# A change to a kernel

A Trainium2 kernel in raw Bass. Each change is traced through the code before it is run; then its result is given, and at the end why.

## The inputs

From the reference program:

~~~python
D_MODEL = 1024
BATCH = 1
SEQ = 256
DEPTH = 2
DEC_BATCH = 1
DEC_SEQ = 32
PAST_LEN = 256
CHUNK = 64
A_CHUNK = 128
A_WIDTH = D_MODEL // 2
A_GROUPS = 4
A_GROUP_DIM = A_WIDTH // A_GROUPS
B_HEAD_DIM = 64
B_HEADS = D_MODEL // 128
B_WIDTH = B_HEADS * B_HEAD_DIM
B_PREV_CHUNKS = 8
B_REACH = B_PREV_CHUNKS * CHUNK
REL_CLIP = 128
C_WIDTH = D_MODEL // 2
CONV_WIDTH = 3
N_BRANCH = 3
BRANCH_WIDTH = D_MODEL // 2
IN_COLS = 2 * A_WIDTH + 3 * B_WIDTH + 3 * C_WIDTH + N_BRANCH * D_MODEL
D_FF = ((8 * D_MODEL // 3 + 255) // 256) * 256
N_EXPERTS = 8
TOP_K = 2
D_FF_EXPERT = 7 * D_MODEL // 2
EPS = 1e-6
NEG_INF = -1e30
kernel_name = 'hybrid_stream_encoder_step'
_drawn_inputs = setup_inputs
def setup_inputs(seed: int = 0) -> dict:
    key = jax.random.key(seed)
    ks = jax.random.split(key, 24)
    nrm = jax.random.normal
    f32 = jnp.float32
    d = D_MODEL
    keep = min(B_REACH, PAST_LEN)
    n_dense = (DEPTH + 1) // 2
    n_moe = DEPTH // 2
    return {
        'x_prompt': nrm(ks[0], (BATCH, SEQ, d), f32),
        'x_sample': nrm(ks[1], (DEC_BATCH, DEC_SEQ, d), f32),
        'cache_attn_k': nrm(ks[2], (DEPTH, DEC_BATCH, keep, B_HEADS, B_HEAD_DIM), f32),
        'cache_attn_v': nrm(ks[3], (DEPTH, DEC_BATCH, keep, B_HEADS, B_HEAD_DIM), f32),
        'state_conv': nrm(ks[4], (DEPTH, DEC_BATCH, CONV_WIDTH - 1, C_WIDTH), f32),
        'norm_mix_g': 1.0 + 0.05 * nrm(ks[5], (DEPTH, d), f32),
        'w_in': nrm(ks[6], (DEPTH, d, IN_COLS), f32) * d ** -0.5,
        'gmlp_norm_g': 1.0 + 0.05 * nrm(ks[7], (DEPTH, A_WIDTH), f32),
        'gmlp_ws': nrm(ks[8], (DEPTH, A_GROUPS, A_CHUNK, A_CHUNK), f32) * (0.5 * A_CHUNK ** -0.5),
        'gmlp_bs': 1.0 + 0.1 * nrm(ks[9], (DEPTH, A_GROUPS, A_CHUNK), f32),
        'attn_rel_bias': 0.5 * nrm(ks[10], (DEPTH, B_HEADS, 2 * REL_CLIP + 1), f32),
        'conv_w': nrm(ks[11], (DEPTH, CONV_WIDTH, C_WIDTH), f32) * CONV_WIDTH ** -0.5,
        'w_branch': nrm(ks[12], (DEPTH, N_BRANCH, BRANCH_WIDTH, d), f32) * BRANCH_WIDTH ** -0.5,
        'w_out': nrm(ks[13], (DEPTH, d, d), f32) * d ** -0.5,
        'norm_ffn_g': 1.0 + 0.05 * nrm(ks[14], (DEPTH, d), f32),
        'ffn_w1': nrm(ks[15], (n_dense, d, D_FF), f32) * d ** -0.5,
        'ffn_w3': nrm(ks[16], (n_dense, d, D_FF), f32) * d ** -0.5,
        'ffn_w2': nrm(ks[17], (n_dense, D_FF, d), f32) * D_FF ** -0.5,
        'moe_router': nrm(ks[18], (n_moe, d, N_EXPERTS), f32) * d ** -0.5,
        'moe_router_b': 0.01 * nrm(ks[19], (n_moe, N_EXPERTS), f32),
        'moe_w1': nrm(ks[20], (n_moe, N_EXPERTS, d, D_FF_EXPERT), f32) * d ** -0.5,
        'moe_w3': nrm(ks[21], (n_moe, N_EXPERTS, d, D_FF_EXPERT), f32) * d ** -0.5,
        'moe_w2': nrm(ks[22], (n_moe, N_EXPERTS, D_FF_EXPERT, d), f32) * D_FF_EXPERT ** -0.5,
        'final_norm_g': 1.0 + 0.05 * nrm(ks[23], (d,), f32),
    }
def setup_inputs(seed=0):
    import zlib
    import numpy as np
    out = dict(_drawn_inputs(seed))
    spreads = {}
    factors = {}
    for name, (base, spread) in spreads.items():
        noise = np.random.default_rng([zlib.crc32(name.encode()), seed]).standard_normal(out[name].shape)
        drawn = base * np.exp(spread * noise) if base else spread * noise
        out[name] = __import__('jax').numpy.asarray(drawn.astype(out[name].dtype))
    for name, factor in factors.items():
        out[name] = (out[name] * factor).astype(out[name].dtype)
    return out
~~~

## The kernel

This version passes the check below. Parts that the changes do not touch are left out, as marked.

~~~python
import numpy as np
import concourse.bass as bass
from concourse import mybir
from contextlib import ExitStack
P = 128
D = 1024
DT = D // P
SEQ, DEC = 256, 32
TOK = SEQ + DEC
TILES = [(0, 128), (128, 128), (256, 32)]
HALF = D // 2
BT = HALF // P
HEADS, DH = 8, 64
CHUNK = 64
# ... lines 15 to 19 left out
EXPERTS = 8
# ... lines 21 to 23 left out
MASKED = -1e30
SCALE = DH ** -0.5
RING = 4
EXPERT_RING = 6
UNIT = 256
KB = UNIT // P
UNITS = FFE // UNIT
# ... lines 31 to 33 left out
CHUNKS = 4
JOB_CHUNKS = 6 * UNITS
JOB_MATRICES = 3 * UNITS
MAX_JOBS = EXPERTS + 4
BIAS_W = 384
# ... lines 39 to 51 left out
def weight_stream():
# ... lines 53 to 59 left out
    return {n: i for i, n in enumerate(names)}
STREAM = weight_stream()
LEAD = len(STREAM)
def slot_of(i):
    return i % RING
def loads_of(i):
    return i // RING + 1
def mixer_groups(l):
# ... lines 68 to 76 stand in the diff
    for b in range(BT):
        g += [("pt", l, 2 * b), ("pt", l, 2 * b + 1), ("pv", l, b)]
    for h in range(2):
        for b in range(3):
            g += [("gate", l, 12 * h + 4 * b + j) for j in range(4)]
# ... lines 82 to 89 left out
UNIT_AT = {"first": 0, "odd": 1, "next": 2, "last": UNITS - 1}
CHUNKS_IN = {"first": 4, "odd": 8, "next": 14, "last": JOB_CHUNKS - 4}
def counted(names):
    return len([n for n in names if n[0] != "ag"])
class Groups:
    def __init__(self):
        self.at, self.total, self.next, self.banks = {}, 0, 0, 8
        self.last = [[] for _ in range(8)]
    def add(self, names):
        for n in names:
            b, self.next = self.next, (self.next + 1) % self.banks
            self.at[n] = (b, self.total, list(self.last[b]))
            self.last[b] = [(n, "same")]
            self.total += counted([n])
    def close_loop(self, names, turns, back, end):
        for b in range(8):
            inside = [n for n in names if self.at[n][0] == b]
            if inside:
                self.at[inside[0]][2].append((inside[-1], back))
                self.last[b] = [(inside[-1], end)]
        self.total += (turns - 1) * counted(names)
        self.next = (self.at[names[-1]][0] + 1) % self.banks
def number_groups():
# ... lines 113 to 122 left out
    g.add([("gather0", h) for h in range(2)])
    start = g.total
    g.add([("ag", "first"), ("tr", "first")])
# ... lines 126 to 128 left out
    g.add([("ag", "last"), ("tr", "last"), ("dwt", 0)] + [("gather", h) for h in range(2)])
    g.add([("scatter", j) for j in range(DT)])
    per_job = g.total - start
    g.close_loop([n for n in g.at if g.at[n][1] >= start], 1, "last_job", "last_job")
    g.total = start
    g.add([("norm", 4)])
    return g.at, counted(turn), per_job
GROUP, PER_TURN, PER_JOB = number_groups()
# ... lines 137 to 144 stand in the diff
            v = self.i * per_turn + v
        return v
    def full(self, name):
        return self.value(GROUP[name][1] + 1, PER_JOB, PER_TURN)
    def chunk(self, c, in_turn):
        return self.value(c + 1, JOB_CHUNKS, 12 if in_turn else 0)
# ... lines 151 to 153 left out
def last_uses():
    uses = []
    for n in STREAM:
        kind = n[0]
        if kind in ("va", "v"):
            uses.append((kind, n[1], n[2], 2))
        elif kind == "branch":
            uses.append(("branch", n[1], n[2], n[3], 3))
        elif kind == "gate":
            b, h, k = n[2] // 4, n[2] // 2 % 2, n[2] % 2
            uses.append(("gate", n[1], 12 * h + 4 * b + 2 * k + 1))
        elif kind in ("w1", "w3", "w2"):
            uses.append({"w1": ("a", ("dense", n[1]), KB - 1), "w3": ("g", ("dense", n[1]), KB - 1),
                         "w2": ("y", ("dense", n[1]), DT - 1)}[kind])
        else:
            uses.append((kind, n[1], 2 * n[2] + 1))
    return uses
LAST_USE = last_uses()
MIXER_SUMS = 2 * DT
def encoder(nc, x_t, vecs, w_in, cache_k_t, cache_v, ws_t, bs, g_v, bias_rev, w_branch, w_out,
# ... lines 174 to 177 left out
    with ctx:
# ... lines 179 to 182 left out
        bias_ext = nc.dram_tensor("bias_ext", [2, P, HEADS * EXT], f32).ap()
# ... lines 184 to 193 left out
        before = sb("before", [P, P])
        slot_id = sb("slot_id", [P, TOK])
        rank = sb("rank", [P, 3, EXPERTS])
# ... lines 197 to 211 left out
        bias = sb("bias", [P, HEADS, BIAS_W])
        bias2 = spare1[:, 1536:2112].rearrange("p (a b) -> p a b", a=2)
        attn = sb("attn", [P, 4416])
        prob = attn[:, 0:3072].rearrange("p (h c) -> p h c", h=HEADS)
        prob2 = attn[:, 3072:3648].rearrange("p (h c) -> p h c", h=2)
        pt = attn[:, 3648:4416].rearrange("p (h c) -> p h c", h=2)
        top = sb("top", [P, 2 * HEADS + 2])
        total = sb("total", [P, 2 * HEADS + 2])
        part = sb("part", [P, 2 * HEADS + 2])
# ... lines 221 to 231 left out
        w_hi = [sb(f"w_hi{i}", [P, CHUNK_W], f32r) for i in range(CHUNKS)]
        w_lo = [sb(f"w_lo{i}", [P, CHUNK_W], f32r) for i in range(CHUNKS)]
        he_hi, he_lo = (sb(n, [P, DT, SLOT], f32r) for n in ("he_hi", "he_lo"))
        hid_hi, hid_lo = (sb(n, [P, KB, SLOT], f32r) for n in ("hid_hi", "hid_lo"))
        rw = sb("rw", [P, DT, EXPERTS])
        rb = sb("rb", [P, EXPERTS])
        place = sb("place", [P, 3, EXPERTS])
        weight = sb("weight", [P, 3, EXPERTS])
        job_expert = sb("job_expert", [1, MAX_JOBS + 1], i32)
        job_base = sb("job_base", [P, MAX_JOBS + 1])
        job_count = sb("job_count", [1, 2], i32)
        starts = sb("starts", [P, EXPERTS + 1])
        job_no = sb("job_no", [P, MAX_JOBS + 1])
        job_hit = sb("job_hit", [P, MAX_JOBS + 1, EXPERTS])
# ... lines 246 to 248 left out
        ext = attn[:, 0:HEADS * EXT].rearrange("p (h c) -> p h c", h=HEADS)
        h_tok = rows_flat[:, 0:3 * D].rearrange("p (n d) -> p n d", n=3)
        bias_flat = bias[:, :, :].rearrange("p a b -> p (a b)")
# ... lines 252 to 288 left out
        bias_loaded = sem("bias_loaded")
        bias2_loaded = sem("bias2_loaded")
        bias_masked = sem("bias_masked")
# ... lines 292 to 297 left out
        top_ready = sem("top_ready")
        exp_ready = sem("exp_ready")
# ... lines 300 to 309 left out
        x_ready = sem("x_ready")
# ... lines 311 to 322 left out
        chunk_used = sem("chunk_used")
        hid_hi_ready = sem("hid_hi_ready")
        jobs_ready = sem("jobs_ready")
# ... lines 326 to 332 left out
        def chunk_at(at, half):
            return at % EXPERT_RING, (2 * at + half) % CHUNKS
        def bank(name, rows=P, cols=TOK, row0=0):
            return psum[row0:row0 + rows, GROUP[name][0], 0:cols]
        def reader(name):
            kind, at = name[0], name[1:]
            if kind in ("a", "g", "y"):
                (_, u), j = at
                n, ready = {"a": (KB, silu_ready), "g": (KB, hid_ready), "y": (DT, sum_ready)}[kind]
                return ready, n * u + j + 1, 0, 0
            if kind in ("ag", "tr"):
                u = at[0]
                per_turn = 4 if u in ("odd", "next") else 0
                return hid_ready, KB * DENSE_UNITS + 2 * UNIT_AT[u] + (1 if kind == "ag" else 2), 2 * UNITS, per_turn
            if kind == "branch":
                l, hf, b, j = at
                return branch_read, 24 * l + 12 * hf + 4 * b + j + 1, 0, 0
            if kind in ("va", "v"):
                l, hf, n = at
                return {"va": vg_ready, "v": v_ready}[kind], 6 * l + 3 * hf + n + 1, 0, 0
            if kind == "htok":
                return htok_ready, 2 * at[0] + at[1] + 1, 0, 0
            if kind == "gather0":
                return he_ready, at[0] + 1, 0, 0
            once = {"gather": (he_ready, 2, 2), "dwt": (spread_t_ready, 1, 0), "scatter": (x_ready, DT, MIXER_SUMS)}
            if kind in once:
                ready, n, base = once[kind]
                return ready, base + at[0] + 1, n, 0
            if kind in ("logits", "counts"):
                return {"logits": logits_read, "counts": count_ready}[kind], 1, 0, 0
            if kind == "norm":
                return rms_ready, at[0] + 1, 0, 0
            ready, per_layer, first = {
                "ua": (u_ready, BT, 0), "q": (qk_ready, 2 * BT, 0), "k": (qk_ready, 2 * BT, BT),
                "s": (score_ready, HEADS + 2, 0), "s2": (score_ready, HEADS + 2, HEADS),
                "cin": (cin_ready, BT, 0), "gc": (gc_read, BT, 0), "gb": (c_ready, BT, 0),
                "mixed": (mixed_read, BT, 0), "gate": (gate_ready, 24, 0), "pt2": (pt2_ready, 2, 0),
                "pt": (pt_ready, HEADS, 0), "pv": (b_ready, BT, 0), "out": (x_ready, DT, 0)}[kind]
            return ready, per_layer * at[0] + first + at[1] + 1, 0, 0
        block = ctx.enter_context(nc.Block())
        @block.sync
        def _(sp):
# ... lines 375 to 380 left out
            def mixer(l):
                for n in mixer_matrices(l):
                    i = STREAM[n]
                    s = slot_of(i)
                    if n[0] == "branch":
                        _, _, half, b = n
                        src = w_branch[l, b, :, half * 512:(half + 1) * 512]
# ... lines 388 to 394 left out
            for u in range(DENSE_UNITS + 1):
                if u < DENSE_UNITS:
                    for k, w in enumerate((w1, w3)):
# ... lines 398 to 411 left out
            def split_before(job, m, turn):
                at = m + JOB_MATRICES - len(EXPERT_STREAM) if m >= TAIL else m
                value = job * JOB_CHUNKS + 2 * (at - EXPERT_RING + 1 + (0 if turn is None else EXPERT_RING))
                sp.wait_ge(split, value if turn is None else turn * (2 * EXPERT_RING) + value)
            def other_matrices(job, e):
                for m in range(EXPERT_RING, TAIL):
                    split_before(job, m, None)
                    expert_matrix(e, m, EXPERT_STREAM[m][1])
                with sp.Fori(0, TURNS - 1) as i:
                    for m in range(HEAD, TAIL):
                        split_before(job, m, i)
                        expert_matrix(e, m, i * 2 + (2 + EXPERT_STREAM[m][1]))
                for m in range(TAIL, len(EXPERT_STREAM)):
                    split_before(job, m, None)
# ... lines 426 to 434 left out
            sp.wait_ge(jobs_ready, 1)
            last_job = sp.value_load(job_count[0:1, 1:2], min_val=EXPERTS - 1, max_val=MAX_JOBS - 1)
            with sp.Fori(0, last_job) as job:
                e = sp.value_load(job_expert[0:1, bass.ds(job, 1)], min_val=0, max_val=EXPERTS - 1)
                other_matrices(job, e)
                e_next = sp.value_load(job_expert[0:1, bass.ds(job + 1, 1)], min_val=0, max_val=EXPERTS - 1)
                for m in range(EXPERT_RING):
                    sp.wait_ge(split, job * JOB_CHUNKS + (JOB_CHUNKS + 2 * (m - EXPERT_RING + 1)))
                    expert_matrix(e_next, m, EXPERT_STREAM[m][1])
            e = sp.value_load(job_expert[0:1, bass.ds(last_job, 1)], min_val=0, max_val=EXPERTS - 1)
            other_matrices(last_job, e)
        @block.gpsimd
        def _(pool):
# ... lines 448 to 450 left out
            nc.gpsimd.iota(slot_id[:, :], pattern=[[1, TOK]], base=0, channel_multiplier=0,
                           allow_small_or_imprecise_dtypes=True).then_inc(made, 1)
            nc.gpsimd.iota(job_no[:, :], pattern=[[1, MAX_JOBS + 1]], base=0, channel_multiplier=0,
                           allow_small_or_imprecise_dtypes=True).then_inc(made, 1)
            nc.gpsimd.iota(rank[:, :, :], pattern=[[0, 3], [-1, EXPERTS]], base=EXPERTS, channel_multiplier=0,
                           allow_small_or_imprecise_dtypes=True).then_inc(made, 1)
            pool.wait_ge(pool_step, 3)
            nc.gpsimd.affine_select(out=ident[:, :], in_=ident[:, :], compare_op=ALU.not_equal, fill=1.0,
                                    base=0, pattern=[[-1, P]], channel_multiplier=1).then_inc(made, 1)
            nc.gpsimd.affine_select(out=before[:, :], in_=before[:, :], compare_op=ALU.is_gt, fill=0.0,
                                    base=0, pattern=[[1, P]], channel_multiplier=-1).then_inc(made, 1)
# ... lines 462 to 471 left out
            def bias_rows():
                for l in range(2):
                    if l:
                        pool.wait_ge(ext_stored, 16 * l)
                    pool.dma_start(ext[:, :, EXT // 2 - 1:EXT - 1],
                                   bias_rev[l:l + 1, :, 0:TAB - 1].broadcast_to([P, HEADS, TAB - 1]),
# ... lines 478 to 480 left out
            def bias_tiles(l):
                row = HEADS * EXT
                pool.dma_start(bias[:, :, :], bass.AP(bias_ext.tensor, bias_ext[l].offset + 127,
                                                      [[row - 1, P], [EXT, HEADS], [1, BIAS_W]])
                               ).then_inc(bias_loaded, 16)
# ... lines 486 to 497 left out
            pool.dma_start(rb[:, :], router_b.broadcast_to([P, EXPERTS])).then_inc(layer_in[5], 16)
# ... lines 499 to 521 left out
        def _(act):
            turns = Turns()
# ... lines 524 to 527 left out
            def squares(n):
# ... lines 529 to 531 left out
                for k in range(DT):
                    if n == 0:
                        act.wait_ge(x_in[k // 4], 16)
                    if n in (1, 3):
                        act.wait_ge(x_ready, DT * (n // 2) + k + 1)
# ... lines 537 to 546 stand in the diff
                nc.scalar.activation(dst, bank(name, rows, cols), func, scale=scale).then_inc(done, 1)
            for l in range(2):
                squares(NORM_OF_LAYER[l])
                root(NORM_OF_LAYER[l])
# ... lines 551 to 568 stand in the diff
                    for n, (t0, rows) in enumerate(TILES):
                        evacuate(("va", l, hf, n), vg[0:rows, n, hf * 256:(hf + 1) * 256], rows, 256, vg_ready,
                                 ACT.Gelu_apprx_tanh)
                act.wait_ge(vg_ready, 6 * (l + 1))
                for n, (t0, rows) in enumerate(TILES):
                    spare, at = GELU_BUFS[n]
                    nc.scalar.activation(spare[0:rows, at:at + 2, 0:256], vg[0:rows, n, :].rearrange("p (a b) -> p a b", a=2),
                                         ACT.Square, accum_out=vsq[0:rows, n:n + 1]).then_inc(vsq_ready, 1)
                act.wait_ge(vsq_ready, 3 * (l + 1))
# ... lines 578 to 583 stand in the diff
                    evacuate(("cin", l, j), z[:, j, 2:2 + TOK], P, TOK, cin_ready)
                for r in range(2):
                    act.wait_ge(bank_full, turns.full(("pt2", l, r)))
                    src = bank(("pt2", l, r), P, 384).rearrange("p (a b) -> p a b", a=3)
                    nc.scalar.activation(pt2[:, r, 0:2, :], src[:, 0:2, :], ACT.Copy)
                    nc.scalar.activation(pt2[0:DEC, r, 2, :], src[0:DEC, 2, :], ACT.Copy).then_inc(pt2_ready, 1)
                for hd in range(HEADS):
                    if hd >= 2:
                        act.wait_ge(bank_full, turns.full(("pv", l, hd // 2 - 1)))
                    evacuate(("pt", l, hd), pt[:, hd % 2, :], P, 384, pt_ready)
# ... lines 594 to 604 left out
                            evacuate(("a", ("dense", u), b), silu[:, KB * (u % 2) + b, :], P, TOK, silu_ready, ACT.Silu)
            act.wait_ge(gap_ready, 1)
            nc.scalar.activation(rs[:, 5, :], rs[:, 4, :], ACT.Exp).then_inc(gap_exp, 1)
            for n, (t0, rows) in enumerate(TILES):
                for hf in range(2):
# ... lines 610 to 622 stand in the diff
                _, value, per_job, per_turn = reader(("ag", u))
                act.wait_ge(hid_ready, turns.value(value - 1, per_job, per_turn))
                act.wait_ge(chunk_used, turns.chunk(CHUNKS_IN[u], u in ("odd", "next")))
                nc.scalar.activation(e_silu, bank(("ag", u), P, UNIT), ACT.Silu).then_inc(silu_ready, 1)
            def hid_high(u):
# ... lines 628 to 640 stand in the diff
                hid_high("first")
                with act.Fori(0, TURNS) as i:
                    turns.i = i
                    for first, u in ((4, "odd"), (7, "next")):
                        round_chunk(first, 0, True)
                        round_chunk(first, 1, True)
                        round_chunk(first + 1, 0, True)
                        silu_unit(u)
                        round_chunk(first + 1, 1, True)
                        if u == "odd":
                            round_chunk(first + 2, 0, True)
                            round_chunk(first + 2, 1, True)
                            hid_high(u)
                    round_chunk(9, 0, True)
                    round_chunk(9, 1, True)
                    hid_high("next")
                    turns.i = None
                round_chunk(JOB_MATRICES - 2, 0)
                round_chunk(JOB_MATRICES - 2, 1)
                round_chunk(JOB_MATRICES - 1, 0)
# ... lines 661 to 673 stand in the diff
        def _(dve):
            turns = Turns()
            steps = [0]
            def done(ins):
# ... lines 678 to 681 left out
            def full(name):
                dve.wait_ge(bank_full, turns.full(name))
# ... lines 684 to 691 left out
            def hidden(u, parity):
                for b in range(KB):
                    name = ("g", u, b)
                    full(name)
                    ready, count, per_job, per_turn = reader(("a", u, b))
                    dve.wait_ge(ready, turns.value(count, per_job, per_turn))
                    nc.vector.tensor_tensor(hid[:, KB * parity + b, :], silu[:, KB * parity + b, :], bank(name),
                                            ALU.mult).then_inc(hid_ready, 1)
            def sums(u, dst):
                for j in range(DT):
                    name = ("y", u, j)
                    full(name)
                    ready, count, per_job, per_turn = reader(name)
                    if j == 0 and u != ("dense", 0):
                        dve.wait_ge(ready, turns.value(count - 1, per_job, per_turn))
# ... lines 707 to 716 left out
            def extend_rows(l):
                dve.wait_ge(ext_loaded, 16 * (l + 1))
                done(nc.vector.tensor_copy(ext[:, :, 0:EXT // 2 - 1], ext[:, :, EXT // 2 - 1:EXT // 2].broadcast_to([P, HEADS, EXT // 2 - 1])))
                settle()
                nc.vector.memset(ext[:, :, EXT - 1:EXT], 0.0).then_inc(ext_ready, 1)
            dve.wait_ge(vec_in, 16)
            dve.wait_ge(made, 5)
            for l in range(2):
                norm(NORM_OF_LAYER[l], VEC_MIX + DT * l, h_ready)
# ... lines 726 to 737 stand in the diff
                    p = bank(("s", l, hd), P, 384)
                    nc.vector.scalar_tensor_tensor(out=prob[:, hd, 0:128], in0=p[:, 0:128], scalar=SCALE,
                                                   in1=bias[:, hd, 256:384], op0=ALU.mult, op1=ALU.add)
                    ins = nc.vector.scalar_tensor_tensor(out=prob[:, hd, 128:384], in0=p[:, 128:384], scalar=SCALE,
                                                         in1=bias[:, hd, 128:384], op0=ALU.mult, op1=ALU.add)
                    ins.then_inc(score_ready, 1)
                    dve.wait_ge(score_ready, 10 * l + hd + 1)
                    nc.vector.tensor_reduce(top[:, 2 * hd:2 * hd + 1], prob[:, hd, 0:128], AX.X, ALU.max, negate=True)
                    nc.vector.tensor_reduce(top[:, 2 * hd + 1:2 * hd + 2], prob[:, hd, 128:384], AX.X, ALU.max,
                                            negate=True).then_inc(top_ready, 1)
                dve.wait_ge(bias2_loaded, 16 * 8 * (l + 1))
                for r in range(2):
                    full(("s2", l, r))
                    ins = nc.vector.scalar_tensor_tensor(out=prob2[:, r, :], in0=bank(("s2", l, r)), scalar=SCALE,
# ... lines 752 to 754 left out
                nc.vector.tensor_reduce(top[:, 16:18], prob2[:, :, :], AX.X, ALU.max, negate=True).then_inc(top_ready, 1)
                dve.wait_ge(layer_in[0], 16 * (l + 1))
                nc.vector.memset(wst[CHUNK:P, :, 0:CHUNK], 0.0).then_inc(mix_masked, 1)
                dve.wait_ge(vrms_ready, 3 * (l + 1))
                for n, (t0, rows) in enumerate(TILES):
# ... lines 760 to 762 left out
                for n, (t0, rows) in enumerate(TILES):
# ... lines 764 to 804 left out
                for hd in range(HEADS):
                    dve.wait_ge(exp_ready, 9 * l + hd + 1)
                    done(nc.vector.reciprocal(part[:, 2 * hd:2 * hd + 2], total[:, 2 * hd:2 * hd + 2]))
                dve.wait_ge(exp_ready, 9 * l + 9)
                done(nc.vector.reciprocal(part[:, 16:18], total[:, 16:18]))
                settle()
                for r in range(2):
                    ins = nc.vector.tensor_scalar(prob2[:, r, :], prob2[:, r, :], part[:, 16 + r:17 + r], None, ALU.mult)
                ins.then_inc(prob_ready, 1)
                for hd in range(HEADS):
                    for t, (c0, c1) in enumerate(((0, 128), (128, 384))):
                        ins = nc.vector.tensor_scalar(prob[:, hd, c0:c1], prob[:, hd, c0:c1],
                                                      part[:, 2 * hd + t:2 * hd + t + 1], None, ALU.mult)
# ... lines 818 to 839 left out
                for j in range(DT):
# ... lines 841 to 843 left out
                    ins.then_inc(x_ready, 1)
                dve.wait_ge(x_ready, DT * (l + 1))
# ... lines 846 to 854 left out
            def wide(a):
                return rs[:, a, :].rearrange("p (n o) -> p n o", o=1).broadcast_to([P, 3, EXPERTS])
# ... lines 857 to 862 left out
            done(nc.vector.tensor_tensor(rt[:, LG, 0:2], p[:, 0:2, :], rb1.broadcast_to([P, 2, EXPERTS]), ALU.add))
# ... lines 864 to 885 left out
            valid3 = valid[:, :].rearrange("p (n o) -> p n o", o=1).broadcast_to([P, 3, EXPERTS])
# ... lines 887 to 913 left out
            for e in range(EXPERTS):
                done(nc.vector.tensor_tensor(starts[:, e + 1:e + 2], starts[:, e:e + 1], rt[:, TILES_OVER, 2, e:e + 1], ALU.add))
                settle()
            slots = [P, MAX_JOBS + 1, EXPERTS]
            starts_wide = starts[:, 0:EXPERTS].rearrange("p (o e) -> p o e", o=1).broadcast_to(slots)
# ... lines 919 to 924 left out
            done(nc.vector.tensor_copy(job_count[0:1, 0:1], starts[0:1, EXPERTS:EXPERTS + 1]))
            done(nc.vector.tensor_scalar(job_count[0:1, 1:2], starts[0:1, EXPERTS:EXPERTS + 1], -1.0, None, ALU.add))
# ... lines 927 to 932 left out
            nc.vector.tensor_scalar(job_base[:, :], job_base[:, :], float(SLOT), None, ALU.mult).then_inc(jobs_ready, 1)
            dve.wait_ge(jobs_ready, 1)
            def hot_rows(dst, job, e):
                for n, (t0, rows) in enumerate(TILES):
                    nc.vector.tensor_scalar(dst[0:rows, n, :], slot_id[0:rows, 0:SLOT], job_base[0:rows, bass.ds(job, 1)],
                                            place[0:rows, n, bass.ds(e, 1)], ALU.add, ALU.is_equal).then_inc(spread_ready, 1)
            def low_chunk(at, half, in_turn=False):
                s, buf = chunk_at(at, half)
                dve.wait_ge(rounded, turns.value(2 * at + half + 1, JOB_CHUNKS, 12 if in_turn else 0))
                nc.vector.tensor_tensor(w_lo[buf][:, :], expert_ring[s][:, half * CHUNK_W:(half + 1) * CHUNK_W],
                                        w_hi[buf][:, :].bitcast(f32), ALU.subtract).then_inc(split, 1)
            def silu_times_g(u):
                dve.wait_ge(silu_ready, turns.value(KB * DENSE_UNITS + UNIT_AT[u] + 1, UNITS, 2 if u in ("odd", "next") else 0))
                nc.vector.tensor_tensor(e_hid, e_silu, psum[:, GROUP[("ag", u)][0], UNIT:2 * UNIT], ALU.mult).then_inc(hid_ready, 1)
            def hid_low(u):
                dve.wait_ge(hid_hi_ready, turns.value(UNIT_AT[u] + 1, UNITS, 2 if u in ("odd", "next") else 0))
                nc.vector.tensor_tensor(hid_lo[:, :, :].rearrange("p a b -> p (a b)"), bank(("tr", u), P, KB * SLOT),
                                        hid_hi[:, :, :].bitcast(f32).rearrange("p a b -> p (a b)"), ALU.subtract).then_inc(hid_ready, 1)
            def gathered_low(name, value):
                dve.wait_ge(he_hi_ready, value)
                tiles = slice(4 * name[1], 4 * name[1] + 4)
                nc.vector.tensor_tensor(he_lo[:, tiles, :].rearrange("p a b -> p (a b)"), bank(name, P, 512),
# ... lines 955 to 970 stand in the diff
                hid_low("first")
                hot_rows(spread, job + 1, e_next)
                hot_rows(wspread, job, e)
                dve.wait_ge(spread_ready, job * 9 + 9)
                for n, (t0, rows) in enumerate(TILES):
                    nc.vector.tensor_scalar(wspread[0:rows, n, :], wspread[0:rows, n, :], weight[0:rows, n, bass.ds(e, 1)],
                                            None, ALU.mult).then_inc(spread_ready, 1)
                with dve.Fori(0, TURNS) as i:
                    turns.i = i
                    for first, u in ((4, "odd"), (7, "next")):
                        low_chunk(first, 0, True)
                        low_chunk(first, 1, True)
                        low_chunk(first + 1, 0, True)
                        silu_times_g(u)
                        low_chunk(first + 1, 1, True)
                        if u == "odd":
                            low_chunk(first + 2, 0, True)
                            low_chunk(first + 2, 1, True)
                            hid_low(u)
                    low_chunk(9, 0, True)
                    low_chunk(9, 1, True)
                    hid_low("next")
                    turns.i = None
                low_chunk(JOB_MATRICES - 2, 0)
                low_chunk(JOB_MATRICES - 2, 1)
                low_chunk(JOB_MATRICES - 1, 0)
# ... lines 997 to 1012 stand in the diff
            turns = Turns()
            def take(name):
                for n, when in GROUP[name][2]:
                    ready, value, per_job, per_turn = reader(n)
                    if when == "last_turn":
                        value -= per_turn
                    if when == "end_of_turns":
                        value += (TURNS - 1) * per_turn
                    if when == "last_job":
                        value -= per_job
                    pe.wait_ge(ready, turns.value(value, per_job, 0 if when == "end_of_turns" else per_turn))
# ... lines 1024 to 1047 left out
            def rows_of(seg, l):
                for hf in range(2):
# ... lines 1050 to 1052 left out
                    for n, (t0, rows) in enumerate(TILES):
# ... lines 1054 to 1058 left out
            def scores(l):
                pe.wait_ge(qk_ready, 8 * (l + 1))
                pe.wait_ge(layer_in[3], 16 * (l + 1))
                for hd in range(HEADS):
                    r0, j = DH * (hd % 2), hd // 2
                    q, k = q_t[r0:r0 + DH, j, :], key_t[r0:r0 + DH, j, :]
                    take(("s", l, hd))
                    p = bank(("s", l, hd), P, 384)
                    nc.tensor.matmul(p[:, 0:128], q[:, 0:128], k[:, 0:128], start=True, stop=True)
                    give(nc.tensor.matmul(p[:, 128:384], q[:, 128:256], k[:, 0:256], start=True, stop=True))
                for r in range(2):
                    take(("s2", l, r))
                    for j in range(4):
                        p = bank(("s2", l, r), DEC, TOK, 32 * j)
                        q = q_t[DH * r:DH * r + DH, j, SEQ:TOK]
                        nc.tensor.matmul(p[:, 0:PAST], q, ck_t[DH * r:DH * r + DH, j, :], start=True, stop=True,
                                         tile_position=(DH * r, 32 * j))
                        ins = nc.tensor.matmul(p[:, PAST:TOK], q, key_t[DH * r:DH * r + DH, j, SEQ:TOK], start=True, stop=True,
                                               tile_position=(DH * r, 32 * j))
                    give(ins)
            def mixed(l):
                pe.wait_ge(vn_ready, 3 * (l + 1))
                pe.wait_ge(mix_masked, l + 1)
                for j in range(BT):
                    take(("mixed", l, j))
                    for n, (t0, rows) in enumerate(TILES):
# ... lines 1085 to 1087 left out
            def attention(l):
                pe.wait_ge(prob_ready, 9 * l + 1)
                for r in range(2):
                    take(("pt2", l, r))
                    for n, rows in enumerate((P, P, DEC)):
                        ins = nc.tensor.transpose(bank(("pt2", l, r), rows, 384)[:, n * P:(n + 1) * P],
                                                  prob2[:, r, n * P:n * P + rows], ident[:, :])
                    give(ins)
                for b in range(BT):
                    for hd in (2 * b, 2 * b + 1):
                        pe.wait_ge(prob_ready, 9 * l + hd + 2)
                        take(("pt", l, hd))
                        p = bank(("pt", l, hd), P, 384)
                        for n in range(3):
                            ins = nc.tensor.transpose(p[:, n * P:(n + 1) * P], prob[:, hd, n * P:(n + 1) * P], ident[:, :])
# ... lines 1103 to 1108 left out
                    for hd in (2 * b, 2 * b + 1):
                        pe.wait_ge(pt_ready, 8 * l + hd + 1)
                        p = bank(("pv", l, b), DH, TOK, DH * (hd % 2))
                        t, c = pt[:, hd % 2, :], slice(DH * hd, DH * hd + DH)
# ... lines 1113 to 1115 left out
                        r, j = hd % 2, hd // 2
# ... lines 1117 to 1121 left out
            def branches(l):
                for hf in range(2):
                    for b, (src, ready) in enumerate(((a_t, a_ready), (b_t, b_ready), (c_t, c_ready))):
# ... lines 1125 to 1174 left out
            pe.wait_ge(zeroed, 3)
            pe.wait_ge(made, 5)
            for l in range(2):
                mean(NORM_OF_LAYER[l])
# ... lines 1179 to 1187 stand in the diff
                mixed(l)
                attention(l)
                branches(l)
                project_out(l)
# ... lines 1192 to 1207 left out
            for n, (t0, rows) in enumerate(TILES):
# ... lines 1209 to 1224 left out
            for n, (t0, rows) in enumerate(TILES):
                for hf in range(2):
                    take(("htok", n, hf))
                    for k in range(4):
                        ins = nc.tensor.transpose(bank(("htok", n, hf), rows, 512)[:, k * P:(k + 1) * P],
                                                  h[:, 4 * hf + k, t0:t0 + rows], ident[:, :])
# ... lines 1231 to 1240 stand in the diff
                                                   spread[0:rows, n, :], start=(n == 0), stop=(n == 2))
                            if kind == "gather0" and hf + j + n == 0:
                                ins.then_inc(chunk_used, 1)
                    give(ins)
            def split_chunk(at, half, in_turn):
                c = 2 * at + half
                pe.wait_ge(split, turns.value(c + 1, JOB_CHUNKS, 12 if in_turn else 0))
                return w_hi[c % CHUNKS], w_lo[c % CHUNKS]
            def unit_rows(u, at):
                in_turn = u in ("odd", "next")
                take(("ag", u))
                out = bank(("ag", u), P, 2 * UNIT)
                for m in range(2):
                    p = out[:, m * UNIT:(m + 1) * UNIT]
                    for half in range(2):
                        hi, lo = split_chunk(at + m, half, in_turn)
                        for q in range(4):
                            k = 4 * half + q
# ... lines 1259 to 1262 left out
                        ins.then_inc(chunk_used, 1)
            def transpose_hidden(u):
                take(("tr", u))
                _, value, per_job, per_turn = reader(("ag", u))
                pe.wait_ge(hid_ready, turns.value(value, per_job, per_turn))
# ... lines 1268 to 1270 left out
            def unit_down(u, at):
                _, value, per_job, per_turn = reader(("tr", u))
                if (u, at) == ("next", JOB_MATRICES - 2):
                    value += (TURNS - 1) * per_turn
                before_turn = u == "next" and at == 4
                in_turn = at in (4, 7)
                pe.wait_ge(hid_ready, turns.value(value - (per_turn if before_turn else 0), per_job, per_turn if in_turn else 0))
                for b in range(KB):
                    hi, lo = split_chunk(at, b, in_turn)
                    last = u == "last" and b == KB - 1
                    for h_part, w_part in ((hid_hi, hi), (hid_hi, lo), (hid_lo, hi)):
                        for hf in range(2):
                            ins = nc.tensor.matmul(psum[:, 6 + hf, :], h_part[:, b, :], w_part[:, hf * 512:(hf + 1) * 512],
                                                   start=False, stop=(last and h_part is hid_lo))
                    ins.then_inc(chunk_used, 1)
# ... lines 1286 to 1294 stand in the diff
                unit_rows("first", 0)
                transpose_hidden("first")
                with pe.Fori(0, TURNS) as i:
                    turns.i = i
# ... lines 1299 to 1304 left out
                    turns.i = None
                unit_rows("last", JOB_MATRICES - 4)
                unit_down("next", JOB_MATRICES - 2)
                transpose_hidden("last")
                unit_down("last", JOB_MATRICES - 1)
                pe.wait_ge(spread_ready, job * 9 + 12)
                take(("dwt", 0))
# ... lines 1312 to 1325 stand in the diff
    from concourse.bass_utils import run_bass_kernel_spmd as _run
    a = {k: np.asarray(v) for k, v in inputs.items()}
    def columns(v):
        return v.reshape(-1, P).T
# ... lines 1330 to 1353 left out
    for name, v in arrays.items():
        v = np.ascontiguousarray(v)
        feed[f"in_{name}"] = v
        args[name] = nc.dram_tensor(f"in_{name}", v.shape, mybir.dt.from_np(v.dtype), kind="ExternalInput").ap()
    for name, shape in outs.items():
        args[name] = nc.dram_tensor(f"out_{name}", shape, mybir.dt.float32, kind="ExternalOutput").ap()
# ... lines 1360 to 1363 left out
    k5, v5 = (t.reshape(2, 1, TOK, HEADS, DH) for t in (kt, vr))
# ... lines 1365 to 1367 left out
~~~

## The check

Each version is built for the chip and then run in the instruction-level simulator with its race detector on. The run must end, and the outputs must be finite and agree with the reference within bounds. A version can fail by a data race, a semaphore race, a deadlock, NaN or inf, wrong values, a read of memory that it has not written, or a refusal by the build. The simulator fills memory that was never written with NaN and refuses most reads of bytes that still belong to an earlier tile.

## Change 1, to the kernel above

~~~diff
--- before.py
+++ after.py
@@ -68,9 +68,9 @@
     g = [("norm", 2 * l)]
     g += [("q", l, j) for j in range(BT)] + [("k", l, j) for j in range(BT)]
     g += [("v", l, h, n) for h in range(2) for n in range(3)]
-    g += [("s", l, h) for h in range(HEADS)] + [("s2", l, r) for r in range(2)]
     g += [("ua", l, j) for j in range(BT)]
     g += [("va", l, h, n) for h in range(2) for n in range(3)]
+    g += [("s", l, h) for h in range(HEADS)] + [("s2", l, r) for r in range(2)]
     g += [(s, l, j) for s in ("cin", "gc", "gb") for j in range(BT)]
     g += [("mixed", l, j) for j in range(BT)]
     g += [("pt2", l, r) for r in range(2)]
@@ -137,8 +137,9 @@
 class Turns:
     def __init__(self):
         self.job = self.i = None
+        self.ahead = False
     def value(self, base, per_job, per_turn=0):
-        v = base
+        v = base + (per_job if self.ahead else 0)
         if self.job is not None and per_job:
             v = self.job * per_job + v
         if self.i is not None and per_turn:
@@ -537,10 +538,12 @@
                     elif n == 2:
                         act.wait_ge(sum_ready, DT * (DENSE_UNITS - 1) + k + 1)
                     elif n == 4:
-                        act.wait_ge(x_ready, turns.job * DT + (MIXER_SUMS - DT + k + 1))
+                        act.wait_ge(x_ready, turns.job * DT + (MIXER_SUMS + k + 1))
                     nc.scalar.activation(sq[:, k, :], x[:, k, :], ACT.Square).then_inc(squared, 1)
             def root(n):
+                turns.ahead = n == 4
                 act.wait_ge(bank_full, turns.full(("norm", n)))
+                turns.ahead = False
                 nc.scalar.activation(rms[:, :], bank(("norm", n)), ACT.Sqrt, bias=eps[:, 0:1]).then_inc(rms_ready, 1)
             def evacuate(name, dst, rows, cols, done, func=ACT.Copy, scale=1.0):
                 act.wait_ge(bank_full, turns.full(name))
@@ -551,18 +554,6 @@
                 for hf in range(2):
                     for n, (t0, rows) in enumerate(TILES):
                         evacuate(("v", l, hf, n), v_tok[0:rows, n, hf * 256:(hf + 1) * 256], rows, 256, v_ready)
-                for hd in range(HEADS):
-                    act.wait_ge(top_ready, 9 * l + hd + 1)
-                    for t, (c0, c1) in enumerate(((0, 128), (128, 384))):
-                        ins = nc.scalar.activation(prob[:, hd, c0:c1], prob[:, hd, c0:c1], ACT.Exp,
-                                                   bias=top[:, 2 * hd + t:2 * hd + t + 1],
-                                                   accum_out=total[:, 2 * hd + t:2 * hd + t + 1])
-                    ins.then_inc(exp_ready, 1)
-                act.wait_ge(top_ready, 9 * l + 9)
-                for r in range(2):
-                    ins = nc.scalar.activation(prob2[:, r, :], prob2[:, r, :], ACT.Exp,
-                                               bias=top[:, 16 + r:17 + r], accum_out=total[:, 16 + r:17 + r])
-                ins.then_inc(exp_ready, 1)
                 for j in range(BT):
                     evacuate(("ua", l, j), a_t[:, j, :], P, TOK, u_ready, ACT.Gelu_apprx_tanh)
                 for hf in range(2):
@@ -578,6 +569,18 @@
                 for n, (t0, rows) in enumerate(TILES):
                     nc.scalar.activation(vrs[0:rows, n:n + 1], vsq[0:rows, n:n + 1], ACT.Sqrt, scale=1.0 / HALF,
                                          bias=eps[0:rows, 0:1]).then_inc(vrms_ready, 1)
+                for hd in range(HEADS):
+                    act.wait_ge(top_ready, 9 * l + hd + 1)
+                    for t, (c0, c1) in enumerate(((0, 128), (128, 384))):
+                        ins = nc.scalar.activation(prob[:, hd, c0:c1], prob[:, hd, c0:c1], ACT.Exp,
+                                                   bias=top[:, 2 * hd + t:2 * hd + t + 1],
+                                                   accum_out=total[:, 2 * hd + t:2 * hd + t + 1])
+                    ins.then_inc(exp_ready, 1)
+                act.wait_ge(top_ready, 9 * l + 9)
+                for r in range(2):
+                    ins = nc.scalar.activation(prob2[:, r, :], prob2[:, r, :], ACT.Exp,
+                                               bias=top[:, 16 + r:17 + r], accum_out=total[:, 16 + r:17 + r])
+                ins.then_inc(exp_ready, 1)
                 if l:
                     act.wait_ge(state_stored, 32)
                 for j in range(BT):
@@ -610,13 +613,12 @@
                     evacuate(("htok", n, hf), h_tok[0:rows, n, hf * 512:(hf + 1) * 512], rows, 512, htok_ready)
             def gathered(kind, hf):
                 evacuate((kind, hf), he_hi[:, 4 * hf:4 * hf + 4, :].rearrange("p a b -> p (a b)"), P, 512, he_hi_ready)
-            for hf in range(2):
-                gathered("gather0", hf)
             def round_chunk(at, half, in_turn=False):
                 s, buf = chunk_at(at, half)
                 act.wait_ge(slot_loaded[s], turns.value(16 * (slot_before[s] + at // EXPERT_RING + 1),
                                                         16 * JOB_MATRICES // EXPERT_RING, 16 if in_turn else 0))
-                act.wait_ge(chunk_used, turns.value(max(2 * at + half + 2 - CHUNKS, 1), JOB_CHUNKS, 12 if in_turn else 0))
+                act.wait_ge(chunk_used, turns.value(2 * at + half + 2 - CHUNKS if turns.ahead else max(2 * at + half + 2 - CHUNKS, 1),
+                                                    JOB_CHUNKS, 12 if in_turn else 0))
                 nc.scalar.activation(w_hi[buf][:, :], expert_ring[s][:, half * CHUNK_W:(half + 1) * CHUNK_W],
                                      ACT.Copy).then_inc(rounded, 1)
             def silu_unit(u):
@@ -628,13 +630,14 @@
                 act.wait_ge(bank_full, turns.full(("tr", u)))
                 nc.scalar.activation(hid_hi[:, :, :].rearrange("p a b -> p (a b)"), bank(("tr", u), P, KB * SLOT),
                                      ACT.Copy).then_inc(hid_hi_ready, 1)
-            act.wait_ge(jobs_ready, 1)
-            jobs = act.value_load(job_count[0:1, 0:1], min_val=EXPERTS, max_val=MAX_JOBS)
-            with act.Fori(0, jobs) as job:
-                turns.job = job
-                for at in (0, 1, 2):
-                    round_chunk(at, 0)
-                    round_chunk(at, 1)
+            def next_chunks(first, end):
+                turns.ahead = True
+                for c in range(first, end):
+                    round_chunk(c // 2, c % 2)
+                turns.ahead = False
+            def job_units(job, is_last):
+                round_chunk(2, 0)
+                round_chunk(2, 1)
                 round_chunk(3, 0)
                 silu_unit("first")
                 round_chunk(3, 1)
@@ -661,13 +664,26 @@
                 silu_unit("last")
                 round_chunk(JOB_MATRICES - 1, 1)
                 hid_high("last")
+                if not is_last:
+                    next_chunks(0, 3)
                 act.wait_ge(chunk_used, job * JOB_CHUNKS + (JOB_CHUNKS + 1))
                 for hf in range(2):
                     nc.scalar.activation(y_tok[:, hf * 512:(hf + 1) * 512], psum[:, 6 + hf, :], ACT.Copy).then_inc(ytok_ready, 1)
-                for hf in range(2):
-                    gathered("gather", hf)
-                turns.job = None
-            turns.job = jobs
+                if not is_last:
+                    next_chunks(3, 4)
+                    for hf in range(2):
+                        gathered("gather", hf)
+            for c in range(4):
+                round_chunk(c // 2, c % 2)
+            for hf in range(2):
+                gathered("gather0", hf)
+            act.wait_ge(jobs_ready, 1)
+            last_job = act.value_load(job_count[0:1, 1:2], min_val=EXPERTS - 1, max_val=MAX_JOBS - 1)
+            with act.Fori(0, last_job) as job:
+                turns.job = job
+                job_units(job, False)
+            turns.job = last_job
+            job_units(last_job, True)
             squares(4)
             root(4)
         @block.vector
@@ -726,12 +742,12 @@
                 if l == 0:
                     for layer in range(2):
                         extend_rows(layer)
-                dve.wait_ge(bias_loaded, 16 * (l + 1))
-                nc.vector.memset(bias[0:CHUNK, :, 256 + CHUNK:BIAS_W], MASKED).then_inc(bias_masked, 1)
                 for s, dst in (("q", q_t), ("k", key_t)):
                     for j in range(BT):
                         full((s, l, j))
                         nc.vector.tensor_copy(dst[:, j, :], bank((s, l, j))).then_inc(qk_ready, 1)
+                dve.wait_ge(bias_loaded, 16 * (l + 1))
+                nc.vector.memset(bias[0:CHUNK, :, 256 + CHUNK:BIAS_W], MASKED).then_inc(bias_masked, 1)
                 dve.wait_ge(bias_masked, l + 1)
                 for hd in range(HEADS):
                     full(("s", l, hd))
@@ -955,16 +971,16 @@
                                         he_hi[:, tiles, :].bitcast(f32).rearrange("p a b -> p (a b)"), ALU.subtract
                                         ).then_inc(he_ready, 1)
             hot_rows(spread, 0, 0)
-            for hf in range(2):
-                gathered_low(("gather0", hf), hf + 1)
-            jobs = dve.value_load(job_count[0:1, 0:1], min_val=EXPERTS, max_val=MAX_JOBS)
-            with dve.Fori(0, jobs) as job:
-                turns.job = job
+            def next_chunks(first, end):
+                turns.ahead = True
+                for c in range(first, end):
+                    low_chunk(c // 2, c % 2)
+                turns.ahead = False
+            def job_units(job, is_last):
                 e = dve.value_load(job_expert[0:1, bass.ds(job, 1)], min_val=0, max_val=EXPERTS - 1)
                 e_next = dve.value_load(job_expert[0:1, bass.ds(job + 1, 1)], min_val=0, max_val=EXPERTS - 1)
-                for at in (0, 1, 2):
-                    low_chunk(at, 0)
-                    low_chunk(at, 1)
+                low_chunk(2, 0)
+                low_chunk(2, 1)
                 low_chunk(3, 0)
                 silu_times_g("first")
                 low_chunk(3, 1)
@@ -997,16 +1013,29 @@
                 silu_times_g("last")
                 low_chunk(JOB_MATRICES - 1, 1)
                 hid_low("last")
+                if not is_last:
+                    next_chunks(0, 3)
                 full(("dwt", 0))
                 nc.vector.tensor_copy(wspread_t, bank(("dwt", 0))).then_inc(spread_t_ready, 1)
-                for hf in range(2):
-                    gathered_low(("gather", hf), job * 2 + (hf + 3))
+                if not is_last:
+                    next_chunks(3, 4)
+                    for hf in range(2):
+                        gathered_low(("gather", hf), job * 2 + (hf + 3))
                 dve.wait_ge(x_ready, job * DT + MIXER_SUMS)
                 for j in range(DT):
                     full(("scatter", j))
                     nc.vector.tensor_tensor(x[:, j, :], x[:, j, :], bank(("scatter", j)), ALU.add).then_inc(x_ready, 1)
-                turns.job = None
-            dve.wait_ge(x_ready, jobs * DT + MIXER_SUMS)
+            for c in range(4):
+                low_chunk(c // 2, c % 2)
+            for hf in range(2):
+                gathered_low(("gather0", hf), hf + 1)
+            last_job = dve.value_load(job_count[0:1, 1:2], min_val=EXPERTS - 1, max_val=MAX_JOBS - 1)
+            with dve.Fori(0, last_job) as job:
+                turns.job = job
+                job_units(job, False)
+            turns.job = last_job
+            job_units(last_job, True)
+            dve.wait_ge(x_ready, last_job * DT + (MIXER_SUMS + DT))
             norm(4, VEC_FIN, y_out)
         @block.tensor
         def _(pe):
@@ -1179,9 +1208,9 @@
                 features("q", l)
                 features("k", l)
                 rows_of("v", l)
-                scores(l)
                 features("ua", l)
                 rows_of("va", l)
+                scores(l)
                 features("cin", l)
                 features("gc", l)
                 features("gb", l)
@@ -1231,10 +1260,10 @@
                     give(ins)
             pe.wait_ge(htok_ready, 6)
             pe.wait_ge(count_ready, 1)
-            def gather(kind):
+            def gather(kind, tiles=4):
                 for hf in range(2):
                     take((kind, hf))
-                    for j in range(4):
+                    for j in range(tiles):
                         at = (4 * hf + j) * P
                         for n, (t0, rows) in enumerate(TILES):
                             ins = nc.tensor.matmul(bank((kind, hf), P, 512)[:, j * P:(j + 1) * P], h_tok[0:rows, n, at:at + P],
@@ -1286,9 +1315,8 @@
             pe.wait_ge(spread_ready, 3)
             gather("gather0")
             pe.wait_ge(jobs_ready, 1)
-            jobs = pe.value_load(job_count[0:1, 0:1], min_val=EXPERTS, max_val=MAX_JOBS)
-            with pe.Fori(0, jobs) as job:
-                turns.job = job
+            last_job = pe.value_load(job_count[0:1, 1:2], min_val=EXPERTS - 1, max_val=MAX_JOBS - 1)
+            def job_units(job, is_last):
                 pe.wait_ge(he_ready, job * 2 + 2)
                 for hf in range(2):
                     nc.tensor.matmul(psum[:, 6 + hf, :], zero_row[:, 0:P], zero_row, start=True, stop=False)
@@ -1312,14 +1340,18 @@
                 for n, (t0, rows) in enumerate(TILES):
                     ins = nc.tensor.transpose(bank(("dwt", 0))[:, t0:t0 + rows], wspread[0:rows, n, :], ident[0:rows, 0:rows])
                 give(ins)
-                gather("gather")
+                gather("gather", 1 if is_last else 4)
                 pe.wait_ge(ytok_ready, job * 2 + 2)
                 pe.wait_ge(spread_t_ready, job + 1)
                 for j in range(DT):
                     take(("scatter", j))
                     give(nc.tensor.matmul(bank(("scatter", j)), y_tok[:, j * P:(j + 1) * P], wspread_t, start=True, stop=True))
-                turns.job = None
-            turns.job = jobs
+            with pe.Fori(0, last_job) as job:
+                turns.job = job
+                job_units(job, False)
+            turns.job = last_job
+            job_units(last_job, True)
+            turns.ahead = True
             mean(4)
 def kernel(**inputs):
     import concourse.bacc as _bacc
~~~

### Trace

1. Hunks in order.
 - `mixer_groups`: the "s"/"s2" groups move behind "ua"/"va", so PSUM banks and `bank_full` numbers shift.
 - `Turns`: a new `ahead` flag adds one `per_job`.
 - `squares`/`root`: the n == 4 counts are rewritten for `last_job`.
 - ACT mixer: the Exp block on `prob`/`prob2` moves behind the vg squares.
 - ACT experts: the "gather0" evacuation moves, `round_chunk` gets an ahead branch, and `next_chunks` and `job_units` are new; the last job is peeled.
 - DVE mixer: the `bias` memset moves behind the q/k copies.
 - DVE experts: same peel and `next_chunks`; `gathered_low` for "gather" is skipped in the last job.
 - PE: `scores(l)` moves behind va; `gather` gets `tiles`; the last job is peeled with `gather("gather", 1 if is_last else 4)`; `ahead` is set for `mean(4)`.

2. Mixer group order. PE now runs q, k, v, ua, va, s, s2, cin, which is the new list order. With ua at 0..3, va at 4..9 and s at 10..17, s0 reuses the bank of ua2 on eight banks; its reader is `u_ready`, raised by ACT before the Exp block. ua0 reuses the bank of k2, read by DVE through `qk_ready`. cin0 reuses the bank of s2 in list terms ("s", l, 2), read by DVE through `score_ready`. No cycle in these.

3. Engine order in the mixer. DVE copies q and k, masks `bias`, does the scores, then waits `vrms_ready`. ACT raises `vrms_ready` before it waits `top_ready`. DVE raises `top_ready` before it waits `vrms_ready`. Neither blocks the other. The `bias` memset still precedes its readers by `dve.wait_ge(bias_masked, l + 1)`.

4. Does the Square scratch hit `bias2`? Formerly ACT's `act.wait_ge(top_ready, 9 * l + 9)` stood before `nc.scalar.activation(spare[0:rows, at:at + 2, 0:256], ...)`, so `bias2` was dead by then. That order is gone. `bias2` is `spare1[:, 1536:2112]`; `GELU_BUFS` and the placement of `vg` are in lines left out. Nothing printed shows an overlap, so this remains a possibility only.

5. Chunk counts, with FFE = 3584: UNITS 14, JOB_MATRICES 42, JOB_CHUNKS 84. Before the loop ACT rounds c = 0..3 on `chunk_used` 1, which PE raises at its first "gather0" matmul. That matmul needs `htok_ready` and `spread_ready` 3, raised by ACT and DVE earlier in their programs. The slots are loaded by Sync; the initial loads are in lines left out, but Sync's loop starts at `m = EXPERT_RING`, consistent with the first six being loaded ahead.

6. Chunks rounded ahead. c = 0 waits `chunk_used` job*84 + 82, that is the initial 1 plus chunks 0..80. Buffer 0 was last held by chunk 80, so the count is exact. c = 2 waits 84 (chunk 82 used) and c = 3 waits 85 (chunk 83 used). DVE waits `rounded` job*84 + 84 + c + 1, which matches ACT's order. `slot_loaded` goes up by 16*7 per job, and Sync's reload of m = 0 waits `split` job*84 + 74, which covers chunks 72 and 73 of matrix 36 in slot 0. m = 1 waits 76. No wait here depends on an ahead chunk itself.

7. Tail of a middle job. ACT does c = 0..2, waits job*84 + 85, copies `y_tok`, does c = 3, then evacuates "gather". DVE does c = 0..2, copies dwt, does c = 3, then `gathered_low`. PE finishes `unit_down("last")`, does dwt, does gather, then waits `ytok_ready` and `spread_t_ready`. ACT's y copies need only PE's down products; DVE's dwt copy needs only PE's transposes. This proceeds, and `he_ready` rises by 2.

8. The last job. What happens to the PSUM banks of its "gather" groups? PE still calls `gather("gather", 1)`, so `take` and `give` run and `bank_full` stays in step. On ACT, `gathered("gather", hf)` sits under `if not is_last`; on DVE, `gathered_low(("gather", hf), ...)` too. The printed increment of `he_ready` is the `.then_inc(he_ready, 1)` in `gathered_low`. Its total: 2 from "gather0", then 2 for each of the `last_job` looped jobs, so 2 + 2*last_job.

9. Who waits on that reader? `number_groups` adds `[("gather", h) for h in range(2)]` and directly after `[("scatter", j) for j in range(DT)]`, eight groups. `Groups.add` hands banks round robin, `(self.next + 1) % self.banks`, with at most 8 banks, and records `list(self.last[b])` for each. The two gathers and eight scatters are ten consecutive groups, so some scatter must land on gather 0's bank.
 - With 8 banks it is scatter 6.
 - If the left-out lines reduce the count to 6, which the fixed `psum[:, 6 + hf, :]` accumulators suggest, it is scatter 4.
 - Either way its list holds `(("gather", 0), "same")`, as `self.last[b] = [(n, "same")]` was set by the gather.
 `close_loop` appends only to the first group of each bank inside the loop and does not remove that entry.

10. The value of the wait. `reader(("gather", 0))` gives `(he_ready, 2 + 0 + 1, 2, 0)`: value 3, per_job 2. `take` with "same" changes nothing, and `turns.ahead` is still False on PE. So PE waits `he_ready >= 2*last_job + 3` with `turns.job = last_job`. With last_job = 7 the wait is for 17; the count stops at 16. In the looped jobs the same wait is met: job 0 needs 3 and gets 3, then 4; a middle job 3 needs 9 and gets 9.

11. Can anything else lift `he_ready`? The wait `pe.wait_ge(he_ready, job * 2 + 2)` at each job's start fits exactly two per job, and `reader` for "gather0" gives 1 and 2, so no spare increment fits the passing counts. DVE in the last job goes on to `full(("scatter", j))`, and waits there for PE's scatter. PE waits on DVE's missing increment, ACT waits in `squares(4)` for `x_ready`. All three stop.

12. The remaining counts. `squares(4)` wants last_job*8 + 16 + k + 1, the last job's sums, and `norm` on DVE is behind last_job*8 + 24; both are right in themselves. `root` and `mean(4)` with `ahead` land on the count formerly written with `jobs`. They are never reached.

13. Weighing. The possible overlap of step 4 would show earlier, in layer 0, but rests on unseen buffers. Steps 8 to 11 follow on every schedule, for any legal number of banks and jobs: the peeled last job drops the reader of "gather" while a scatter group still waits for that reader. The forecast is a hang in the last expert job, with PE stopped in `take(("scatter", j))`.

Verdict before the run: it deadlocks (chance of passing: 4 in 100).

### Result

The version deadlocked.

~~~text
DeadlockException: Deadlock detected!
simulate(): machine quiescent with 11 timeline(s) still parked — deadlock:
  The program has branches, so an instruction said to be still to come may never run.
  Core 0: PE is stuck at I-7321 (Matmult, kernel.py:1348): he_ready (Sem170) is 16 and must be >= 17. Everything found on this core that adds to it has run; DVE I-3119 (TensorTensor, kernel.py:970) is the last in program order.
  Core 0: PL is stuck at I-703 (DMACopy, kernel.py:516): y_out (Sem178) is 0 and must be >= 8. DVE I-3451 (TensorScalarPtr, kernel.py:705) would add 1, but comes 10 instructions after I-3432, where DVE is stuck; 7 more instructions would add to it.
  Core 0: ACT is stuck at I-1717 (Activation, kernel.py:542): x_ready (Sem160) is 76 and must be >= 77. DVE I-3432 (TensorTensor, kernel.py:1027) would add 1, but DVE is stuck at it; 3 more instructions would add to it.
  Core 0: DVE is stuck at I-3432 (TensorTensor, kernel.py:1027): bank_full (Sem106) is 582 and must be >= 583. PE I-7321 (Matmult, kernel.py:1348) would add 1, but PE is stuck at it; 4 more instructions would add to it.
  Core 0: SP is stuck at I-7365 (EventSemaphore, just after kernel.py:411): barrier_Pool_Activation_PE_DVE_SP_release (Sem97) is 0 and must be >= 1. PL I-7368 (EventSemaphore) w
~~~

## Trying a fix

Step 10 of the trace found this wait: PE needs `he_ready` 17 and gets 16, with last_job = 7. DVE's `x_ready` 76 is 16 + 56 + 4, so the group is scatter 4, the six-bank case of step 9. The wait needs dropping where "gather" is unread.

~~~diff
--- before.py
+++ after.py
@@ -1041,6 +1041,8 @@
         def _(pe):
             turns = Turns()
-            def take(name):
+            def take(name, gather_unread=False):
                 for n, when in GROUP[name][2]:
+                    if gather_unread and n[0] == "gather":
+                        continue
                     ready, value, per_job, per_turn = reader(n)
                     if when == "last_turn":
@@ -1345,5 +1347,5 @@
                 pe.wait_ge(spread_t_ready, job + 1)
                 for j in range(DT):
-                    take(("scatter", j))
+                    take(("scatter", j), is_last)
                     give(nc.tensor.matmul(bank(("scatter", j)), y_tok[:, j * P:(j + 1) * P], wspread_t, start=True, stop=True))
             with pe.Fori(0, last_job) as job:
~~~

Scatters 4 and 5 of the last job skip only waits for absent readers. PE alone wrote those banks since their earlier readers, whom the gathers awaited, so PE's queue order covers the overwrite, and `bank_full` keeps its numbering. Looped jobs keep every wait. The remaining risk is a fault after the hang, in `mean(4)` with `ahead` or the unseen final norm; the printed counts agree. Chance of passing: 86 in 100.

The patched version passed the check.

The run confirms that the last job ends without the two `he_ready` increments and that the check finds no fault later; the patched version was not run on a chip. The patch cures the fault: nobody reads the "gather" results of the last job, so the skipped waits protected nothing. It gives up none of the change's skipped work. PE's shortened "gather" still runs unread and keeps the `bank_full` numbering. That scatter 5 also skips rests on the six-bank count, in left-out lines.

## Why change 1 failed

The rule is in the code: a group that reuses a bank waits in `take` for its predecessor's reader, and `reader` computes that count as if the reader ran in every job. A job that drops the reader must therefore also drop or recount the wait, or raise the count in another way. The original kernel made both `gathered` and `gathered_low` calls in every turn of its loop, which kept the count in step.

The failing version would hang a chip too (not run): the count cannot reach the awaited value, and the Trainium skill's page on debugging hangs lists unsatisfiable semaphore waits as a cause.

The trace in hindsight. Steps 8 to 10 decided it, and they hold. Step 9 left the bank count open because its lines are not printed; the stop fits its six-bank case. Step 10's assumed `last_job` agrees with the message.

Step 4's doubt over `spare` and `bias2` rested on left-out lines. The patched version keeps the change's new order and showed no race in the simulator. Step 5 likewise inferred the initial loads from Sync's loop start. The run went past those waits.

To carry over. When one trip of a loop drops a consumer that raises a semaphore, list every later wait on that semaphore, waits for bank reuse included, and recount the total from that trip on.
